# A change to a kernel

A Trainium2 kernel in Tile for eight cores. Each change is traced through the code before it is run; then its result is given, and at the end why.

## The inputs

From the reference program:

~~~python
D_MODEL = 1024
BATCH = 1
SEQ = 1024
DEPTH = 1
N_META = 16
CHUNK = 64
HG_HEADS = 4
HG_DK = 128
HG_DV = 128
GDN_HEADS = 4
GDN_DK = 128
GDN_DV = 128
CONV_W = 4
HG_WIDTH = HG_HEADS * HG_DK
GDN_WIDTH = GDN_HEADS * GDN_DV
D_MIX = HG_WIDTH + GDN_WIDTH
IN_COLS = 4 * HG_WIDTH + 4 * GDN_WIDTH + 2 * GDN_HEADS
EPS = 1e-6
kernel_name = "hymba_hgrn2_gated_deltanet_layer"
_drawn_inputs = setup_float32
def setup_float32(seed: int = 0) -> dict:
    key = jax.random.key(0)
    ks = jax.random.split(key, 14)
    f32 = jnp.float32
    x = jax.random.normal(ks[0], (BATCH, SEQ, D_MODEL), f32)
    meta_tokens = jax.random.normal(ks[1], (N_META, D_MODEL), f32)
    norm_w = 1.0 + 0.02 * jax.random.normal(ks[2], (DEPTH, D_MODEL), f32)
    w_in = jax.random.normal(ks[3], (DEPTH, D_MODEL, IN_COLS), f32) * D_MODEL ** -0.5
    conv_w = jax.random.normal(ks[4], (DEPTH, CONV_W, 3 * GDN_WIDTH), f32) * CONV_W ** -0.5
    hg_lb_logits = 0.5 * jax.random.normal(ks[5], (DEPTH + 1, HG_WIDTH), f32)
    hg_norm_w = 1.0 + 0.02 * jax.random.normal(ks[6], (DEPTH, HG_DV), f32)
    gdn_A_log = jnp.log(jax.random.uniform(ks[7], (DEPTH, GDN_HEADS), f32, 1.0, 16.0))
    dt = jnp.exp(jax.random.uniform(ks[8], (DEPTH, GDN_HEADS), f32, jnp.log(0.001), jnp.log(0.1)))
    gdn_dt_bias = dt + jnp.log(-jnp.expm1(-dt))
    gdn_norm_w = 1.0 + 0.02 * jax.random.normal(ks[9], (DEPTH, GDN_DV), f32)
    w_out = jax.random.normal(ks[10], (DEPTH, D_MIX, D_MODEL), f32) * D_MIX ** -0.5
    final_norm_w = 1.0 + 0.02 * jax.random.normal(ks[11], (D_MODEL,), f32)
    return {"x": x, "meta_tokens": meta_tokens, "norm_w": norm_w, "w_in": w_in, "conv_w": conv_w,
            "hg_lb_logits": hg_lb_logits, "hg_norm_w": hg_norm_w, "gdn_A_log": gdn_A_log,
            "gdn_dt_bias": gdn_dt_bias, "gdn_norm_w": gdn_norm_w, "w_out": w_out,
            "final_norm_w": final_norm_w}
def setup_float32(seed=0):
    import zlib
    import numpy as np
    out = dict(_drawn_inputs(seed))
    spreads = {}
    factors = {'norm_w': 3.43, 'hg_norm_w': 7.387, 'gdn_norm_w': 7.229, 'final_norm_w': 2.829}
    for name, (base, spread) in spreads.items():
        noise = np.random.default_rng([zlib.crc32(name.encode()), seed]).standard_normal(out[name].shape)
        drawn = base * np.exp(spread * noise) if base else spread * noise
        out[name] = __import__('jax').numpy.asarray(drawn.astype(out[name].dtype))
    for name, factor in factors.items():
        out[name] = (out[name] * factor).astype(out[name].dtype)
    return out
def setup_inputs():
    return {k: jnp.asarray(v).astype(jnp.bfloat16) for k, v in setup_float32(0).items()}
~~~

## The kernel

This version passes the check below. Parts that the changes do not touch are left out, as marked.

~~~python
import numpy as np
from concourse import mybir, bass
from concourse.libnrt import PhysicalAddress, get_dma_mask_from_physical, logical_to_physical_core_id
ACT = mybir.ActivationFunctionType
ALU = mybir.AluOpType
BF = mybir.dt.bfloat16
F32 = mybir.dt.float32
U16 = mybir.dt.uint16
NEG = -30000.0
SET_SILU = "silu_and_others"
SET_LNEXP = "natural_log_exp_and_others"
SET_EXP = "exp_and_others"
T = 528
NT = 264
EPS = 1e-6
def input_shard_spec():
    return {}
def _rank_target(arm, rank):
    l = arm.logical
    t = logical_to_physical_core_id(l - l % 8 + rank, arm.node_id_4)
    pa = PhysicalAddress.from_phys(t, node_id=arm.node_id_4)
    return pa.pnc, pa.rid, get_dma_mask_from_physical(arm.pa.phys, t)
# ... lines 23 to 55 left out
def kernel(tc, ins, outs):
    with tc.manual_schedule():
        _kernel(tc, ins, outs)
def _kernel(tc, ins, outs):
    nc = tc.nc
    out = outs[0]
    V, S, G, PE, SP = nc.vector, nc.scalar, nc.gpsimd, nc.tensor, nc.sync
# ... lines 63 to 67 left out
    with ExitStack() as es:
# ... lines 69 to 72 left out
        def sb(name, shape, dt=BF):
            return P1.tile(shape, dt, name=name)
        def psb(name):
            return psP.tile([128, 512], F32, name=name, tag="b")
        def ps(name, shape=(128, 512), dt=F32):
            return psM.tile(list(shape), dt, name=name, tag="m")
        cw = cb_np.shape[1]
        CB = sb("CB", [128, cw])
        CF = sb("CF", [128, 24], F32)
        def C(k):
            o, n = off[k]
            return CB[:, o:o + n]
        ident = C("ident")
# ... lines 86 to 98 left out
        S.dma_start(out=CB[:, 0:n0], in_=cb_d[:, 0:n0])
        S.dma_start(out=xp[16:32, :], in_=x[0, 496:512, :])
# ... lines 101 to 107 left out
        wraw = {}
        def load_w(name, base, t=None):
            if t is None:
                t = sb("w_" + name, [128, 8, 128])
            wraw[name] = t
            SP.dma_start(out=t[:, :, 0:128], in_=w_in[0, :, bass.ds(j128 + base, 128)].rearrange("(k p) c -> p k c", p=128))
        def load_x(i):
            SP.dma_start(out=xt[i][:], in_=x[0, bass.ds(half * 512 + 128 * i, 128), :])
# ... lines 116 to 152 left out
        AT = sb("AT", [128, 4, 128])
        gout = sb("gout", [128, 7, 1024])
        LV = (1, 2, 4, 8, 16, 32, 64)
# ... lines 156 to 163 left out
        def eps_rsqrt(o, ssq, n, parts):
            t = P2.tile([128, 1], F32, name="rs_t", tag="rs_t")
            S.activation(t[0:parts], ssq, ACT.Ln, scale=1.0 / n, bias=epst[0:parts])
            S.activation(o, t[0:parts], ACT.Exp, scale=-0.5)
# ... lines 168 to 171 left out
        def conv_diag(nm, eng):
            g = {"gq": 0, "gk": 1, "gv": 2}[nm]
            for tap in range(4):
                c = 3 * tap + g
                eng.tensor_scalar(dg[nm, tap][:], ident, cvw[:, c:c + 1], 1.0, op0=ALU.mult, op1=ALU.mult)
# ... lines 177 to 182 left out
        RB = sb("RB", [128, T], F32)
# ... lines 184 to 186 left out
        def x_sq(i):
            xx, n = (xp, 32) if i == 0 else (xt[i - 1], 128)
            S.activation(scrA[0:n], xx[:], ACT.Square, accum_out=ssq[0:n, i:i + 1])
        def x_rs(a, b):
            t = P2.tile([128, 5], F32, name="rs_x", tag="rs_x")
            S.activation(t[:, a:b], ssq[:, a:b], ACT.Ln, scale=1.0 / 1024, bias=epst[:])
            S.activation(rs[:, a:b], t[:, a:b], ACT.Exp, scale=-0.5)
        def x_split(a, b):
            V.tensor_copy(rsb[:, 0, a:b], rs[:, a:b])
            V.tensor_tensor(rsb[:, 1, a:b], rs[:, a:b], rsb[:, 0, a:b], op=ALU.subtract)
        def x_rb(h):
            p = rbp[h] = ps("rb%d" % h)
            parts = [(0, 0, 32, selm[:]), (16, 1, 128, ident), (144, 2, 128, ident[:, 0:120])] if h == 0 else \
                [(0, 2, 128, ident[:, 120:128]), (8, 3, 128, ident), (136, 4, 128, ident)]
            for o, c, k, r in parts:
                n = r.shape[-1]
                for i in range(2):
                    PE.matmul(p[:, o:o + n], lhsT=rsb[0:k, i, c:c + 1].to_broadcast([k, 128]), rhs=r, start=(i == 0), stop=(i == 1), skip_group_check=True)
            if h == 0:
                for i in range(2):
                    PE.matmul(p[0:16, 300:301], lhsT=selm[:], rhs=rsb[0:32, i, 0:1], start=(i == 0), stop=(i == 1), skip_group_check=True)
        def x_rbc(h):
            S.copy(RB[:, h * NT:(h + 1) * NT], rbp[h][:, 0:NT])
            if h == 0:
                S.copy(rst[0:16, 4:5], rbp[0][0:16, 300:301])
        def x_tr(i):
            if i < 4:
                pt = ps("pt%d" % i, (128, 8, 128), BF)
                for k in range(8):
                    PE.transpose(pt[:, k, :], xt[i][:, k * 128:(k + 1) * 128], ident)
            else:
                pt = ps("ptp", (128, 8, 16), F32)
                for k in range(8):
                    PE.matmul(pt[:, k, :], lhsT=xp[0:32, k * 128:(k + 1) * 128], rhs=selm[:], start=True, stop=True)
            uts[i] = pt
        def x_ev(i):
            o, n = (16 + 128 * i, 128) if i < 4 else (0, 16)
            V.tensor_tensor(uT[:, :, o:o + n], uts[i][:], nwb[:].unsqueeze(2).to_broadcast([128, 8, n]), op=ALU.mult)
        def proj_half(w, p, h):
            for k in range(8):
                PE.matmul(p, lhsT=w[:, k, 0:128], rhs=uT[:, k, h * NT:(h + 1) * NT], start=(k == 0), stop=(k == 7))
        pjs = {}
        def proj_raw_pe(nm, h):
            pjs[nm, h] = ps("pj_%s%d" % (nm, h), (128, NT))
            proj_half(wraw[nm], pjs[nm, h][:], h)
        def raw_evac(nm, h):
            V.tensor_tensor(raw[nm][:, 3 + h * NT:3 + (h + 1) * NT], pjs[nm, h][:], RB[:, h * NT:(h + 1) * NT], op=ALU.mult)
        def proj_raw(nm, h):
            proj_raw_pe(nm, h)
            raw_evac(nm, h)
        cvT = {nm: sb(nm + "T", [128, T]) for nm in ("gk", "gq", "gv")}
        def conv_half(nm, h):
            pcv = ps("cv_%s%d" % (nm, h), (128, NT))
            for tap in range(4):
                PE.matmul(pcv[:], lhsT=dg[nm, tap][:], rhs=raw[nm][:, h * NT + tap:h * NT + tap + NT], start=(tap == 0), stop=(tap == 3))
            S.activation(cvT[nm][:, h * NT:(h + 1) * NT], pcv[:], ACT.Silu)
        cq = sb("cq", [128, T], F32)
        def conv_v(h, taps=range(4), E=None):
            E = E or V
            o = cq[:, h * NT:(h + 1) * NT]
            for tap in taps:
                i = raw["gq"][:, h * NT + tap:h * NT + tap + NT]
                w = cvw[:, 3 * tap:3 * tap + 1]
                if tap == 0:
                    E.tensor_scalar(o, i, w, 1.0, op0=ALU.mult, op1=ALU.mult)
                else:
                    E.scalar_tensor_tensor(o, i, w, o, op0=ALU.mult, op1=ALU.add)
        def silu_q(h):
            S.activation(cvT["gq"][:, h * NT:(h + 1) * NT], cq[:, h * NT:(h + 1) * NT], ACT.Silu)
        def warm(n):
            pw_ = ps("pwarm")
            for _ in range(n):
                PE.matmul(pw_[:], lhsT=wz[:, 0:128], rhs=wz[:], start=True, stop=True)
# ... lines 260 to 266 left out
        kdB = sb("kdB", [128, 5, 128])
        ukv = sb("ukv", [128, 5, 256])
        uw = sb("uw", [128, 5, 256])
        KinT = sb("KinT", [128, 5, 128])
        ZX = {b: sb("ZX%d" % b, [128, 128]) for b in (1, 2, 4, 8)}
        WXs = sb("WXs", [128, 2, 128])
        def dummy(t, n, w=512):
            for _ in range(n):
                PE.matmul(t[:, 0:w], lhsT=wz[:, 0:128], rhs=wz[:, 0:w], start=True, stop=True)
# ... lines 276 to 283 left out
        pn = ps("pn", (128, 8), BF)
        PE.transpose(pn[:], prn[:], ident[0:8, 0:8])
        V.tensor_copy(nwb[:], pn[:])
        V.tensor_copy(mcol[:].unsqueeze(2), CF[0:32, 0:24].rearrange("p (a r) -> p a r", a=3)[:, 1:2, bass.ds(vp, 1)])
        V.tensor_scalar(selm[:], C("sel")[0:32, :], mcol[:], None, op0=ALU.mult)
        x_tr(0)
        x_tr(4)
# ... lines 291 to 297 left out
        proj_raw_pe("gk", 0)
        pp = psb("pp")[:, 0:29].bitcast(BF)
        PE.transpose(pp, prm[:], ident[0:58, 0:58])
        x_tr(3)
        V.tensor_copy(pc[:], pp)
        V.tensor_copy(cvw[:].unsqueeze(2), pc[:, 0:48].rearrange("p (a h) -> p a h", h=4)[:, :, bass.ds(jv, 1)])
        conv_diag("gk", G)
        conv_diag("gq", G)
        for t in (vh, Am, kdB, ukv, uw, KinT):
            G.memset(t[:, 4, :], 0.0)
        for b in (1, 2, 4, 8):
# ... lines 309 to 329 left out
        def pv_mm(c):
            o, n = chunks[c]
            bnk, col = (c // 2, 130 * (c % 2)) if c < 4 else (0, 260)
            for k in range(8):
                PE.matmul(pvt[bnk][:, col:col + 130], lhsT=uT[:, k, o:o + 128], rhs=wvab[:, k, :], start=(k == 0), stop=(k == 7))
        chunks = [(16 + 128 * c, 128) for c in range(4)] + [(0, 16)]
        conv_half("gq", 1)
        pv_mm(4)
# ... lines 338 to 354 left out
        SP.dma_start(out=fnw[:], in_=ins["final_norm_w"][:].unsqueeze(0).to_broadcast([128, 1024]))
        kT, qT, vgT = cvT["gk"], cvT["gq"], cvT["gv"]
        sqk = sb("sqk", [128, T])
        sqq = sb("sqq", [128, T])
        V.tensor_tensor(sqk[:], kT[:], kT[:], op=ALU.mult)
        V.tensor_tensor(sqq[:], qT[:], qT[:], op=ALU.mult)
        S.preload_act_table_set(SET_LNEXP)
# ... lines 362 to 365 left out
        for c in range(4):
            pv_mm(c)
        pst = ps("pst")
        for c, (o, n) in enumerate(chunks):
            PE.matmul(pst[:, c:c + 1], lhsT=sqk[:, o:o + 128], rhs=C("ones")[:, 0:1], start=True, stop=True)
            PE.matmul(pst[:, 5 + c:6 + c], lhsT=sqq[:, o:o + 128], rhs=C("ones")[:, 0:1], start=True, stop=True)
        PE.matmul(pst[:, 16:32], lhsT=kT[:, 0:128], rhs=kT[:, 0:16], start=True, stop=True)
        aexp = sb("aexp", [128, 4], F32)
        e1 = sb("e1", [128, 2, 5], F32)
# ... lines 375 to 380 left out
        YI = [[psb("Y00"), psb("Y01")], None]
        def act1(o, i, fn, **k3):
            def go():
                S.activation(o, i, fn, **k3)
            return go
        hold = {}
        def f_k():
            S.activation(kf[:], fE[:], ACT.Exp, scale=-1.0, bias=lbt[:, 3:4])
            def post():
                V.tensor_scalar(kf[:, 0:16], kf[:, 0:16], m128, None, op0=ALU.mult)
                G.tensor_copy(kh[:], kf[:])
            return [post]
        f_e = act1(fE[:], fE[:], ACT.Exp)
        f_l = act1(fE[:], fE[:], ACT.Ln, bias=1.0)
        def conv_gv(h):
            pcv = ps("cv_gv%d" % h, (128, NT))
            for tap in range(4):
                PE.matmul(pcv[:], lhsT=dg["gv", tap][:], rhs=raw["gv"][:, h * NT + tap:h * NT + tap + NT], start=(tap == 0), stop=(tap == 3))
            hold["cv", h] = pcv
            return None
        def gv_t(h):
            def go():
                o = gvE[:, h * NT:(h + 1) * NT]
                S.activation(o, hold["cv", h][:], ACT.Tanh, scale=0.5)
                return [lambda: V.scalar_tensor_tensor(vgT[:, h * NT:(h + 1) * NT], o, 1.0, hold["cv", h][:], op0=ALU.add, op1=ALU.mult)]
            return go
        def proj_unit(nm, h):
            p = ps("pj_%s%d" % (nm, h), (128, NT))
            proj_half(wraw[nm], p[:], h)
            return p
        for c in range(2):
            PE.matmul(YI[0][0][:, 128 * c:128 * c + 128], lhsT=kT[:, chunks[c][0]:chunks[c][0] + 128], rhs=kT[:, chunks[c][0]:chunks[c][0] + 128], start=True, stop=True)
        pf0 = proj_unit("f", 0)
        pf1 = ps("pj_f1", (128, NT))
        for k in range(4):
            PE.matmul(pf1[:], lhsT=wraw["f"][:, k, 0:128], rhs=uT[:, k, NT:T], start=(k == 0), stop=False)
        pvm = [p[:, 0:260].rearrange("p (c n) -> p c n", n=130) for p in pvt]
        for c in range(5):
            n = chunks[c][1]
            src = pvm[c // 2][:, c % 2, 128:130] if c < 4 else pvt[0][0:16, 388:390]
            V.scalar_tensor_tensor(adt[0:n, :, c:c + 1].rearrange("p a c -> p (a c)"), src, rst[0:n, c:c + 1], dtm[0:n, :, 0], op0=ALU.mult, op1=ALU.add)
# ... lines 422 to 424 left out
        naex = sb("naex", [128, 5], F32)
        V.tensor_scalar(naex[:], aexp[:, bass.ds(jv, 1)].to_broadcast([128, 5]), -1.0, None, op0=ALU.mult)
        V.tensor_scalar(naex[:, 4:5], naex[:, 4:5], m16, None, op0=ALU.mult)
        S.activation(l1[:], e1[:], ACT.Ln, bias=1.0)
        V.tensor_scalar(st[:, 0:4], pst[:, 0:4], EPS, None, op0=ALU.add)
        V.tensor_scalar(st[0:16, 4:5], pst[0:16, 4:5], EPS, None, op0=ALU.add)
        V.tensor_scalar(st[:, 5:9], pst[:, 5:9], EPS, 128.0, op0=ALU.add, op1=ALU.mult)
        V.tensor_scalar(st[0:16, 9:10], pst[0:16, 9:10], EPS, 128.0, op0=ALU.add, op1=ALU.mult)
        S.activation(lnr[:], st[:], ACT.Ln)
        for c in (4, 0, 1, 2, 3):
            if c < 4:
                S.activation(vh[:, c, :], pvm[c // 2][:, c % 2, 0:128], ACT.Copy, scale=rst[:, c:c + 1])
            else:
                S.activation(vh[0:16, 4, :], pvt[0][0:16, 260:388], ACT.Copy, scale=rst[0:16, 4:5])
        gz = sb("gz", [128, 5], F32)
        gzs = sb("gzs", [128, 2, 5])
# ... lines 441 to 451 left out
        V.scalar_tensor_tensor(bst, lnr[:, 0:5], -0.5, lnb, op0=ALU.mult, op1=ALU.add)
        V.tensor_scalar(lbt[:, 3:4], lbt[:, 2:3], -1.0, None, op0=ALU.mult)
        for i in range(2):
            PE.matmul(pst[:, 32:37], lhsT=C("tri"), rhs=gzs[:, i, :], start=(i == 0), stop=(i == 1))
        for i in range(2):
            PE.matmul(pst[:, 37:42], lhsT=C("ones"), rhs=gzs[:, i, :], start=(i == 0), stop=(i == 1))
        for k in range(4, 8):
            PE.matmul(pf1[:], lhsT=wraw["f"][:, k, 0:128], rhs=uT[:, k, NT:T], start=False, stop=(k == 7))
        YI[1] = [psb("Y10"), psb("Y11")]
        for c in range(2, 4):
            PE.matmul(YI[1][0][:, 128 * (c - 2):128 * (c - 2) + 128], lhsT=kT[:, chunks[c][0]:chunks[c][0] + 128], rhs=kT[:, chunks[c][0]:chunks[c][0] + 128], start=True, stop=True)
        pjs["gv", 0] = ps("pj_gv0", (128, NT))
        gam, gl = pst[:, 32:37], pst[:, 37:42]
        spl = sb("spl", [128, 2, 2, 5])
        V.scalar_tensor_tensor(wsk, lnr[:, 0:5], -0.5, gam, op0=ALU.mult, op1=ALU.subtract)
# ... lines 467 to 469 left out
        V.tensor_tensor(bst, bst, gam, op=ALU.add)
        V.tensor_tensor(fE[:, NT:T], pf1[:], RB[:, NT:T], op=ALU.mult)
        V.tensor_scalar(fE[:], fE[:], 43.0, None, op0=ALU.min)
        gvE = sb("gvE", [128, T], F32)
        V.tensor_tensor(exin[:, 0, :], gl, wsk, op=ALU.add)
        V.tensor_copy(exin[:, 2, :], gl)
        V.tensor_scalar(lnb, lnb, -0.6931471805599453, None, op0=ALU.add)
        def YB(g, a):
            return {0: (0, 0), 128: (1, 0), 256: (1, 256), 384: (0, 256)}[a]
        def YW(c, a):
            b, o = YB(c // 2, a)
            o += 128 * (c % 2)
            return YI[c // 2][b][:, o:o + 128]
        def YG(g, a):
            b, o = YB(g, a)
            return YI[g][b][:, o:o + 256].rearrange("p (c n) -> p c n", n=128)
        def expo_r(p, r, c, start, stop):
            for i in range(2):
                PE.matmul(p, lhsT=spl[:, i, r, c:c + 1].to_broadcast([128, 128]), rhs=ident[:, 0:p.shape[-1]], start=start and i == 0, stop=stop and i == 1, skip_group_check=True)
        dec = sb("dec", [128, 5, 128], F32)
        kw = dict(start=False, stop=True, skip_group_check=True)
        for c in range(4):
            PE.matmul(YW(c, 256), lhsT=ident, rhs=ident, start=(c % 2 == 0), stop=True, skip_group_check=True)
            PE.matmul(YW(c, 384), lhsT=ident, rhs=C("nstrict"), start=False, stop=False, skip_group_check=True)
        for c in range(4):
            expo_r(YW(c, 384), 0, c, False, True)
# ... lines 496 to 501 left out
        S.activation(exo[:], exin[:, 0:4, :], ACT.Exp)
        ckd, ckb, egl, beta = (exo[:, i, :] for i in range(4))
        WT = [P1.tile([128, 2, 128], BF, name="WT%d" % g) for g in range(2)]
        XT = [P1.tile([128, 2, 128], BF, name="XT%d" % g) for g in range(2)]
        def blk(t, b, odd):
            return t.rearrange("p c (m h n) -> p c m h n", h=2, n=b)[:, :, :, odd, :]
        def mkb(b, odd, m=2):
            v = C("inv%d" % b).rearrange("p (m h n) -> p m h n", h=2, n=b)[:, :, odd, :]
            return v.unsqueeze(1).to_broadcast([128, m, 64 // b, b])
        for g in range(2):
# ... lines 512 to 514 left out
            for i in range(2):
                c = a + i
                PE.matmul(YW(c, 128), lhsT=Am[:, c, :], rhs=ident, **kw)
            for i in range(2):
                c = a + i
                PE.matmul(YW(c, 0), lhsT=ident, rhs=Am[:, c, :], start=(i == 0), stop=True, skip_group_check=True)
            S.copy(WT[g][:], YG(g, 128))
            G.tensor_copy(XT[g][:], ident.unsqueeze(1).to_broadcast([128, 2, 128]))
        f_l()
        fk_post = f_k()[0]
        raw_evac("gv", 0)
        V.tensor_scalar(exo[:, 1::2, 4:5], exo[:, 1::2, 4:5], m16, None, op0=ALU.mult)
        def inv_evac(g, b):
            a = 2 * g
            if b > 1:
                V.tensor_tensor(blk(Zt[b][:, a:a + 2, :], b, 0), blk(YG(g, 0), b, 0), mkb(b, 0), op=ALU.mult)
                if b < 64:
                    S.copy(WT[g][:], YG(g, 128))
                S.copy(blk(XT[g][:], b // 2, 1), blk(YG(g, 256), b // 2, 1))
        def inv_mm(g, b):
            for i in range(2):
                c = 2 * g + i
                Z = Zt[b][:, c, :]
                if b < 64:
                    ze = Z.rearrange("p (m h n) -> p m h n", h=2, n=b)[:, :, 0, :]
                    oe = YW(c, 0).rearrange("p (m h n) -> p m h n", h=2, n=b)[:, :, 0, :]
                    PE.matmul(oe, lhsT=WT[g][:, i, :], rhs=ze, **kw)
            for i in range(2):
                c = 2 * g + i
                Z = Zt[b][:, c, :]
                if b < 32:
                    PE.matmul(YW(c, 128), lhsT=Z, rhs=WT[g][:, i, :], **kw)
                xo = XT[g][:, i, :].rearrange("p (m h n) -> p m h n", h=2, n=b)[:, :, 1, :]
                oo = YW(c, 256).rearrange("p (m h n) -> p m h n", h=2, n=b)[:, :, 1, :]
                PE.matmul(oo, lhsT=Z, rhs=xo, **kw)
        qg = sb("qg", [128, 4, 128])
        qkd = sb("qkd", [128, 4, 128])
        eq = sb("eq", [128, 4, 128])
        dec2 = sb("dec2", [128, 4, 128], F32)
        def bc(col, n, a, b):
            return col[0:n, a:b].unsqueeze(2).to_broadcast([n, b - a, 128])
        idg = sb("idg", [128, 4, 128])
        def f_pqk():
            hold["pqk"] = ps("pqk", (128, 4, 128))
            for c in range(4):
                o = chunks[c][0]
                PE.matmul(hold["pqk"][:, c, :], lhsT=kT[:, o:o + 128], rhs=qT[:, o:o + 128], start=True, stop=True)
        def f_pd2():
            p = hold["pd2"] = ps("pd2", (128, 4, 128))
            for c in range(4):
                expo_r(p[:, c, :], 1, c, c == 0, False)
            return [lambda: S.activation(eq[:], p[:], ACT.Exp)]
        def f_pd2m():
            p = hold["pd2"]
            for c in range(4):
                for i in range(2):
                    PE.matmul(p[:, c, :], lhsT=ident, rhs=spl[:, i, 0, c:c + 1].to_broadcast([128, 128]), start=False, stop=False, skip_group_check=True)
                PE.matmul(p[:, c, :], lhsT=ident, rhs=C("nincl"), **kw)
            def post():
                S.activation(dec2[:], p[:], ACT.Exp)
                G.tensor_tensor(qg[:], eq[:], qT[:, 16:T].rearrange("p (c n) -> p c n", n=128), op=ALU.mult)
            return [post]
        def qkd_go():
            V.tensor_tensor(qkd[:], hold["pqk"][:], dec2[:], op=ALU.mult)
        def f_pk():
            p = hold["pk"] = ps("pk", (128, 4, 2, 128), BF)
            for c in range(4):
                o = chunks[c][0]
                PE.transpose(p[:, c, 0, :], kT[:, o:o + 128], ident)
                PE.transpose(p[:, c, 1, :], vgT[:, o:o + 128], ident)
            return [lambda: V.tensor_tensor(ukv[:, 0:4, 0:128], p[:, :, 1, :], bc(beta, 128, 0, 4), op=ALU.mult),
                    lambda: V.tensor_tensor(ukv[:, 0:4, 128:256], p[:, :, 0, :], bc(ckb, 128, 0, 4), op=ALU.mult),
                    lambda: V.tensor_tensor(kdB[:, 0:4, :], p[:, :, 0, :], bc(ckd, 128, 0, 4), op=ALU.mult)]
        def px_a():
            p = hold["px"] = pst[:, 128:512]
            expo_r(p[:, 48:64], 0, 4, True, False)
            PE.matmul(p[:, 48:64], lhsT=ident, rhs=C("nstrict")[:, 0:16], **kw)
            def post():
                S.activation(dec[0:16, 4, 0:16], p[0:16, 48:64], ACT.Exp, bias=exin[0:16, 1, 4:5])
            def post2():
                V.tensor_tensor(Am[0:16, 4, 0:16], pst[0:16, 16:32], dec[0:16, 4, 0:16], op=ALU.mult)
                V.tensor_tensor(ZX[1][0:16, 0:16], Am[0:16, 4, 0:16], C("inv1")[0:16, 0:16], op=ALU.mult)
            return [post, post2]
        def px_b():
            p = hold["px"]
            PE.matmul(p[:, 16:32], lhsT=Am[:, 4, :], rhs=ident[:, 0:16], start=True, stop=True, skip_group_check=True)
            PE.matmul(p[:, 0:16], lhsT=ident, rhs=Am[:, 4, 0:16], **kw)
            PE.matmul(p[:, 32:48], lhsT=ident, rhs=ident[:, 0:16], **kw)
            return [wxs_go]
        def wxs_go():
            V.tensor_copy(WXs[0:16, :, 0:16], pst[0:16, 144:176].rearrange("p (a n) -> p a n", a=2))
        def px_level(b):
            def go():
                p = hold["px"]
                if b < 8:
                    PE.matmul(p[:, 0:16], lhsT=WXs[:, 0, :], rhs=ZX[b][:, 0:16], **kw)
                PE.matmul(p[:, 16:48], lhsT=ZX[b][:], rhs=WXs[:, :, 0:16], **kw)
                def post():
                    if b < 8:
                        V.tensor_tensor(ZX[2 * b][0:16, 0:16], p[0:16, 0:16], C("inv%d" % (2 * b))[0:16, 0:16], op=ALU.mult)
                    wxs_go()
                return [post]
            return go
        def px_t():
            PE.matmul(pst[:, 256:384], lhsT=kT[:, 0:128], rhs=ident, **kw)
            PE.matmul(pst[:, 384:512], lhsT=vgT[:, 0:128], rhs=ident, **kw)
            def post():
                V.tensor_tensor(kdB[0:16, 4, :], pst[0:16, 256:384], ckd[0:16, 4:5].to_broadcast([16, 128]), op=ALU.mult)
                V.tensor_tensor(ukv[0:16, 4, 0:128], pst[0:16, 384:512], beta[0:16, 4:5].to_broadcast([16, 128]), op=ALU.mult)
            return [post]
        def px_u():
            p = hold["px"]
            PE.matmul(p[:, 128:256], lhsT=WXs[:, 1, :], rhs=ukv[:, 4, 0:128], start=True, stop=True)
            return [lambda: V.tensor_copy(uw[0:16, 4, 0:128], p[0:16, 128:256])]
        Gc = sb("Gc", [128, T], F32)
        Gm = Gc[:, 16:T]
        Eiq = sb("Eiq", [128, 512])
        Qin = sb("Qin", [128, 512])
        Dk = sb("Dk", [128, T], F32)
        Eik = sb("Eik", [128, T])
        Kin = sb("Kin", [128, T])
        Dl = {b: sb("Dl%d" % b, [128, 512], F32) for b in (64, 32, 16)}
        El = {b: sb("El%d" % b, [128, 512]) for b in (64, 32, 16)}
        X = {b: sb("X%d" % b, [128, 512]) for b in (64, 32, 16)}
        Dd = sb("Dd", [128, 512], F32)
        Edq = sb("Edq", [128, 512])
        Edk = sb("Edk", [128, 512])
        Qd = sb("Qd", [128, 512])
        Kd = sb("Kd", [128, 512])
        cdec = sb("cdec", [128, 4], F32)
        cc = sb("cc", [128, 4], F32)
        def vw(t, b):
            return t.rearrange("p (c n) -> p c n", n=b)
        def hb(t, b):
            return t.rearrange("p (c h n) -> p c h n", h=2, n=b)
        def hg_scan():
            V.tensor_tensor_scan(Gc[:, 0:272], smask[:, 0:272], lf[:, 0:272], 0.0, op0=ALU.mult, op1=ALU.add)
        def hg_scan2():
            V.tensor_tensor_scan(Gc[:, 272:T], smask[:, 272:T], lf[:, 272:T], 0.0, op0=ALU.mult, op1=ALU.add)
            G.tensor_tensor(vw(Dk[:, 16:T], 128), vw(Gm, 128)[:, :, 127:128].to_broadcast([128, 4, 128]), vw(Gm, 128), op=ALU.subtract)
            G.tensor_tensor(Dk[:, 0:16], Gc[:, 15:16].to_broadcast([128, 16]), Gc[:, 0:16], op=ALU.subtract)
        def hg_d():
            for b in (64, 32, 16):
                g4, d4 = hb(Gm, b), hb(Dl[b][:], b)
                ref = g4[:, :, 0, b - 1:b].to_broadcast([128, 512 // (2 * b), b])
                G.tensor_tensor(d4[:, :, 0, :], ref, g4[:, :, 0, :], op=ALU.subtract)
                G.tensor_tensor(d4[:, :, 1, :], g4[:, :, 1, :], ref, op=ALU.subtract)
            G.tensor_tensor(vw(Dd[:], 16), vw(Gm, 16), vw(Gm, 16)[:, :, 7:8].to_broadcast([128, 32, 16]), op=ALU.subtract)
        def hg_dd():
            V.tensor_scalar(Dd[:], Dd[:], 60.0, -60.0, op0=ALU.min, op1=ALU.max)
        def hg_eiq():
            S.activation(Eiq[:], Gm, ACT.Exp)
        def hg_eik():
            S.activation(Eik[:], Dk[:], ACT.Exp)
            return [lambda: G.tensor_tensor(Kin[:], Eik[:], kh[:], op=ALU.mult)]
        def hg_dq():
            S.activation(Edq[:], Dd[:], ACT.Exp)
            return [lambda: G.tensor_tensor(Qd[:], Edq[:], qh[:, 16:T], op=ALU.mult)]
        def hg_dk():
            S.activation(Edk[:], Dd[:], ACT.Exp, scale=-1.0)
            return [lambda: G.tensor_tensor(Kd[:], Edk[:], kh[:, 16:T], op=ALU.mult)]
        def hg_x(b, h, eng):
            x4, e4 = hb(X[b][:], b), hb(El[b][:], b)
            eng.tensor_tensor(x4[:, :, h, :], e4[:, :, h, :], hb((kh if h == 0 else qh)[:, 16:T], b)[:, :, h, :], op=ALU.mult)
        def hg_kt():
            pkt = ps("pkt", (128, 5, 128), BF)
            for c, (o, n) in enumerate(chunks):
                PE.transpose(pkt[:, c, :], Kin[:, o:o + 128], ident)
            def post():
                S.copy(KinT[:, 0:4, :], pkt[:, 0:4, :])
                S.copy(KinT[0:16, 4, :], pkt[0:16, 4, :])
            return [post]
        def idg_go():
            S.activation(cdec[:], vw(Gm, 128)[:, :, 127:128].rearrange("p c n -> p (c n)"), ACT.Exp)
            G.tensor_copy(cc[:, 1:2], cdec[:, 0:1])
            G.tensor_tensor(cc[:, 2:3], cc[:, 1:2], cdec[:, 1:2], op=ALU.mult)
            G.tensor_tensor(cc[:, 3:4], cc[:, 2:3], cdec[:, 2:3], op=ALU.mult)
        zs = {nm: sb(nm + "_s", [128, T]) for nm in ("zg", "zh", "q")}
        def half_unit(nm, h, part, eng):
            def go():
                if part == 0:
                    hold[nm, h] = (psb("pj_%s%d" % (nm, h))[:, 0:NT] if nm == "zh" or (nm == "zg" and h == 1) else ps("pj_%s%d" % (nm, h), (128, NT)))
                p, w = hold[nm, h], wraw[nm]
                for k in range(4 * part, 4 * part + 4):
                    PE.matmul(p[:], lhsT=w[:, k, 0:128], rhs=uT[:, k, h * NT:(h + 1) * NT], start=(k == 0), stop=(k == 7))
                if part == 1:
                    dst = zs[nm][:, h * NT:(h + 1) * NT]
                    def post():
                        V.tensor_tensor(dst, p[:], RB[:, h * NT:(h + 1) * NT], op=ALU.mult)
                    return [post]
            return go
        zE = {"q": fE, "zg": sb("zgE", [128, T], F32), "zh": sb("zhE", [128, T], F32)}
        zsg = {nm: sb(nm + "S", [128, 512]) for nm in ("zg", "zh")}
        def z_t(nm):
            def go():
                a = 0 if nm == "q" else 16
                S.activation(zE[nm][:, a:T], zs[nm][:, a:T], ACT.Tanh, scale=0.5)
                o = qh[:] if nm == "q" else zsg[nm][:]
                return [lambda: V.scalar_tensor_tensor(o, zE[nm][:, a:T], 1.0, zs[nm][:, a:T], op0=ALU.add, op1=ALU.mult)]
            return go
        sched = {}
        def slot(k, fs):
            for f in fs:
                d = 2
                if isinstance(f, tuple):
                    f, d = f
                for i, r in enumerate(f() or ()):
                    sched.setdefault(k + d + i, []).append(r)
        def run_pend(k):
            for r in sched.pop(k, ()):
                r()
        stsend = sb("stsend", [128, 2, 128])
        SHf = sb("SHf", [128, 4, 128], F32)
        SHb = sb("SHb", [128, 4, 128])
        def hu(nm, h, part):
            return half_unit(nm, h, part, V)
        def hg_r():
            hold["pR"] = ps("pR", (128, 4, 128))
            PE.matmul(pst[:, 384:512], lhsT=KinT[:, 4, :], rhs=vh[:, 4, :], start=True, stop=True)
            for c in range(4):
                PE.matmul(hold["pR"][:, c, :], lhsT=KinT[:, c, :], rhs=vh[:, c, :], start=True, stop=True)
            def post():
                V.tensor_copy(SHf[:, 0, :], pst[:, 384:512])
                S.copy(SHb[:, 0, :], SHf[:, 0, :])
                hg_s(0)
            return [post]
        def hg_s(c):
            dst = SHf[:, c + 1, :] if c < 3 else stsend[:, 0, :]
            V.scalar_tensor_tensor(dst, SHf[:, c, :], cdec[:, c:c + 1], hold["pR"][:, c, :], op0=ALU.mult, op1=ALU.add)
            if c < 3:
                S.copy(SHb[:, c + 1, :], SHf[:, c + 1, :])
        def gvh(part):
            def go():
                if part == 0:
                    pjs["gv", 1] = ps("pj_gv1", (128, NT))
                for k in range(4 * part, 4 * part + 4):
                    PE.matmul(pjs["gv", 1][:], lhsT=wraw["gv"][:, k, 0:128], rhs=uT[:, k, NT:T], start=(k == 0), stop=(k == 7))
                if part == 1:
                    return [lambda: raw_evac("gv", 1)]
            return go
        QH = sb("QH", [128, 512])
        def go_load():
            S.preload_act_table_set(SET_EXP)
        def qin_go():
            G.tensor_tensor(Qin[:], Eiq[:], qh[:, 16:T], op=ALU.mult)
            hg_x(64, 1, G)
            hg_x(32, 1, G)
        def qh_go():
            for c in (1, 2, 3):
                V.tensor_scalar(QH[:, 128 * c:128 * c + 128], Qin[:, 128 * c:128 * c + 128], cc[:, c:c + 1], None, op0=ALU.mult)
        def el(b):
            return act1(El[b][:], Dl[b][:], ACT.Exp)
        def idg2(a):
            def go():
                for c in (a, a + 1):
                    V.tensor_scalar(idg[:, c, :], ident, egl[:, c:c + 1], None, op0=ALU.mult)
            return go
        def lf_go():
            S.activation(lf[:], kf[:], ACT.Ln, scale=-(1.0 - 1e-7), bias=1.0)
        Q = [
            [lambda: conv_gv(0), (px_a, 2), fk_post, gvh(0)], [lf_go, gvh(1), hg_scan],
            [hu("q", 0, 0), go_load, hg_scan2], [hu("q", 0, 1), (gv_t(0), 1), lambda: [hg_d]],
            [lambda: conv_gv(1), (px_b, 1), idg2(0)], [hu("q", 1, 0), (px_t, 1), (px_level(1), 1), el(64)],
            [(f_pd2, 1), (gv_t(1), 1), hg_eiq], [hu("q", 1, 1), (px_level(2), 1), (hg_eik, 1)],
            [(f_pd2m, 1), (px_level(4), 1)], [(f_pk, 1), el(32)],
            [hu("zg", 0, 0), (px_level(8), 1), (z_t("q"), 1), lambda: [hg_x0]], [(hg_kt, 1), idg2(2), idg_go],
            [hu("zg", 0, 1), lambda: [qin_go]], [f_pqk],
        ]
        def hg_x0():
            hg_x(64, 0, G)
            hg_x(32, 0, G)
        rounds = [(g, b) for b in LV for g in range(2)]
        inv_evac(*rounds[0])
        for k_, (g, b) in enumerate(rounds):
            if k_ < 13:
                inv_evac(*rounds[k_ + 1])
            inv_mm(g, b)
            run_pend(k_)
            slot(k_, Q[k_])
        for g in range(2):
            S.copy(blk(XT[g][:], 64, 1), blk(YG(g, 256), 64, 1))
        while sched:
            run_pend(min(sched))
        PT = sb("PT", [128, 4, 128])
        Qe = sb("Qe", [128, 4, 128])
        PP1 = sb("PP1", [128, 128])
        SG = sb("SG", [128, 4, 128])
        puws = []
        for g in range(2):
            puw = psb("puw%d" % g)[:].rearrange("p (i n) -> p i n", i=2)
            puws.append(puw)
            for i in range(2):
                PE.matmul(puw[:, i, :], lhsT=XT[g][:, i, :], rhs=ukv[:, 2 * g + i, :], start=True, stop=True)
        pwt = psb("pwt")
        def pt_go(a):
            V.tensor_tensor(PT[:, a:a + 2, :], idg[:, a:a + 2, :], pwt[:, 128 * a:128 * a + 256].rearrange("p (i n) -> p i n", n=128), op=ALU.subtract)
        def pt_pe(a):
            for i in (a, a + 1):
                PE.matmul(pwt[:, 128 * i:128 * i + 128], lhsT=uw[:, i, 128:256], rhs=kdB[:, i, :], start=True, stop=True)
        px_u_post = px_u()
        hg_r_post = hg_r()
        V.tensor_copy(uw[:, 0:2, 128:256], puws[0][:, :, 128:256])
        S.copy(uw[:, 2:4, 128:256], puws[1][:, :, 128:256])
        px_u_post[0]()
        pt_pe(0)
        pt_pe(2)
        PE.matmul(pst[:, 256:384], lhsT=kdB[:, 4, :], rhs=uw[:, 4, 0:128], start=True, stop=True)
        hu("zg", 1, 0)()
        V.tensor_copy(uw[:, 0:2, 0:128], puws[0][:, :, 0:128])
        S.copy(uw[:, 2:4, 0:128], puws[1][:, :, 0:128])
        pt_go(0)
        V.tensor_copy(SG[:, 0, :], pst[:, 256:384])
        pt_go(2)
        qkd_go()
        hg_dd()
        el(16)()
        dq = hg_dq()
        dk = hg_dk()
        dq[0]()
        dk[0]()
        PPs = {1: PP1}
        def qe(a):
            V.tensor_tensor(Qe[:, a:a + 2, :], qg[:, a:a + 2, :], pwq[:, 128 * a:128 * a + 256].rearrange("p (i n) -> p i n", n=128), op=ALU.subtract)
        def qe_pe(a):
            for i in range(2):
                PE.matmul(pwq[:, 128 * (a + i):128 * (a + i) + 128], lhsT=uw[:, a + i, 128:256], rhs=qkd[:, a + i, :], start=True, stop=True)
        for c in range(4):
            pcc = ps("pcc%d" % c, (128, 2, 128))
            PE.matmul(pcc[:, 0, :], lhsT=kdB[:, c, :], rhs=uw[:, c, 0:128], start=True, stop=False)
            PE.matmul(pcc[:, 0, :], lhsT=PT[:, c, :], rhs=SG[:, c, :], start=False, stop=True)
            if c == 0:
                PE.matmul(pcc[:, 1, :], lhsT=kdB[:, 0, :], rhs=uw[:, 0, 128:256], start=True, stop=True)
            if c == 1:
                zg1_post = hu("zg", 1, 1)()[0]
            if c == 2:
                hu("zh", 0, 0)()
            if c == 3:
                zh0_post = hu("zh", 0, 1)()[0]
            V.tensor_copy(SG[:, c + 1, :] if c < 3 else stsend[:, 1, :], pcc[:, 0, :])
            if c == 0:
                V.tensor_tensor(PP1[:], idg[:, 0, :], pcc[:, 1, :], op=ALU.subtract)
                hg_r_post[0]()
            if c == 1:
                hg_s(1)
                hg_s(2)
            if c == 2:
                hg_s(3)
        zg1_post()
        qh_go()
        stall = sb("stall", [128, 8, 256])
        with tc.collective(replica_groups=group8, shared_outs=[stall[:]], sems=1) as col:
            (recv,) = col.sems
            inc = col.remote_dma_broadcast_einops(stall[:], stsend[:].rearrange("p a b -> p (a b)"), remote_sem=recv, repeat="R p f -> S p R f")
            col.wait_inc(recv, inc, acquire=[stall[:]])
        im1 = sb("im1", [128, 1], F32)
        V.tensor_scalar(im1[:], m128, -1.0, 1.0, op0=ALU.mult, op1=ALU.add)
        pwq = psb("pwq")
        def pp_go(c):
            pps = ps("pps%d" % c)
            PPs[c + 1] = sb("PP%d" % (c + 1), [128, 128])
            PE.matmul(pps[:, 0:128], lhsT=PT[:, c, :], rhs=PPs[c][:], start=True, stop=True)
            S.copy(PPs[c + 1][:], pps[:, 0:128])
        qe_pe(0)
        qe_pe(2)
        pp_go(1)
        hu("zh", 1, 0)()
        pp_go(2)
        zh1_post = hu("zh", 1, 1)()[0]
        zg_post = z_t("zg")()
        hg_x(16, 0, V)
        hg_x(16, 1, V)
        qe(0)
        qe(2)
        zh0_post()
        zh1_post()
        zh_post = z_t("zh")()
        QQ = sb("QQ", [128, 4, 128])
        pA = ps("pA", (128, 4, 128))
        for c in range(4):
            o = 128 * c
            PE.matmul(pA[:, c, :], lhsT=Kd[:, o:o + 128], rhs=Qd[:, o:o + 128], start=True, stop=True)
        for b in (64, 32, 16):
# ... lines 897 to 900 left out
        um = C("upper").bitcast(U16).unsqueeze(1).to_broadcast([128, 4, 128])
        pqq = ps("pqq", (128, 3, 128))
        for c in (1, 2, 3):
            PE.matmul(pqq[:, c - 1, :], lhsT=PPs[c][:], rhs=Qe[:, c, :], start=True, stop=True)
        S.copy(QQ[:, 1:4, :], pqq[:])
        S.preload_act_table_set(SET_LNEXP)
        Sin = sb("Sin", [128, 256])
        zg_post[0]()
        V.copy_predicated(AT[:], um, pA[:])
        V.tensor_scalar(Sin[:], stall[:, bass.ds(jv * 2, 1), :].rearrange("p o f -> p (o f)"), im1[:], None, op0=ALU.mult)
        zh, zg = zsg["zh"], zsg["zg"]
        pog = ps("pog")
        poh = ps("poh")
        for c in range(4):
            sl = slice(128 * c, 128 * c + 128)
            PE.matmul(pog[:, sl], lhsT=uw[:, c, 0:128], rhs=qkd[:, c, :], start=(c == 0), stop=False, skip_group_check=True)
            PE.matmul(pog[:, sl], lhsT=SG[:, c, :], rhs=Qe[:, c, :], **kw)
        for c in range(4):
            sl = slice(128 * c, 128 * c + 128)
            PE.matmul(poh[:, sl], lhsT=SHb[:, c, :], rhs=Qin[:, sl], start=(c == 0), stop=False, skip_group_check=True)
            PE.matmul(poh[:, sl], lhsT=vh[:, c, :], rhs=AT[:, c, :], **kw)
        zh_post[0]()
        for c in range(4):
            sl = slice(128 * c, 128 * c + 128)
            PE.matmul(poh[:, sl], lhsT=Sin[:, 0:128], rhs=(QH if c else Qin)[:, sl], **kw)
        for c in range(4):
            sl = slice(128 * c, 128 * c + 128)
# ... lines 928 to 930 left out
        pout = [psb("pout0"), psb("pout1")]
        pm = ps("pm", (128, 2, 4))
        sqs = [sb("sq%d" % hh, [128, 512]) for hh in range(2)]
        t1s = [sb("t1%d" % hh, [128, 512]) for hh in range(2)]
# ... lines 935 to 937 left out
        def t_go(hh):
            V.scalar_tensor_tensor(t1s[hh][:], po[hh][:], pc[:, 56 + hh:57 + hh], (zh, zg)[hh][:], op0=ALU.mult, op1=ALU.mult)
        def sq_go(hh):
            S.activation(sqs[hh][:], po[hh][:], ACT.Square)
# ... lines 942 to 945 left out
        for hh in (1, 0):
            dummy(pout[0], 2)
            for c in range(4):
                PE.matmul(pm[:, hh, c:c + 1], lhsT=sqs[hh][:, 128 * c:128 * c + 128], rhs=C("ones")[:, 0:1], start=True, stop=True)
            S.activation(lms[hh][:], pm[:, hh, :], ACT.Ln, scale=(0.25, 1.0)[hh] / 128, bias=epst[:])
            S.activation(rrs[hh][:], lms[hh][:], ACT.Exp, scale=-0.5)
        for hh in (1, 0):
            pr = psb("pr%d" % hh)
            for c in range(4):
                PE.matmul(pr[:, 128 * c:128 * c + 128], lhsT=rrs[hh][:, c:c + 1].to_broadcast([128, 128]), rhs=ident, start=True, stop=True)
            V.tensor_tensor(ysend[:, hh, :], t1s[hh][:], pr[:], op=ALU.mult)
        with tc.collective(replica_groups=group8, shared_outs=[yall[:, 0], yall[:, 1]], sems=2) as col:
# ... lines 958 to 961 left out
        for n in range(2):
            PE.matmul(pout[n][:], lhsT=ident, rhs=xr[:, n * 512:(n + 1) * 512], start=True, stop=False)
        for hh in (1, 0):
            for n in range(2):
# ... lines 966 to 973 left out
        for n in range(2):
# ... lines 975 to 977 left out
            if n == 0:
                V.tensor_scalar(rsf[:, 0:1], ssq2[:, 0:1], 1.0 / 1024, EPS, op0=ALU.mult, op1=ALU.add)
        S.activation(rsf[:, 1:2], ssq2[:, 1:2], ACT.Ln, scale=1.0 / 1024, bias=rsf[:, 0:1])
        S.activation(rsf[:, 2:3], rsf[:, 1:2], ACT.Exp, scale=-0.5)
        yo = xt[2]
        NP = 4
        W = 1024 // NP
        for n in range(NP):
            sl = slice(W * n, W * n + W)
            if n % 2 == 0:
                V.tensor_scalar(yo[:, sl], hfn[:, sl], rsf[:, 2:3], None, op0=ALU.mult)
            else:
                S.activation(yo[:, sl], hfn[:, sl], ACT.Copy, scale=rsf[:, 2:3])
        with tc.collective(replica_groups=group8, shared_outs=[gout[:]], sems=NP) as col:
            for arm in tc.SwitchCoreId([mybir.EngineType.Pool], n=512):
# ... lines 993 to 1009 left out
~~~

## The check

Each version is built for the chip and then run in the instruction-level simulator with its race detector on. The run must end, and the outputs must be finite and agree with the reference within bounds. A version can fail by a data race, a semaphore race, a deadlock, NaN or inf, wrong values, a read of memory that it has not written, or a refusal by the build. The simulator fills memory that was never written with NaN and refuses most reads of bytes that still belong to an earlier tile. Tile gives a tile its slot at its first write; tiles of one tag take their slots in the order in which the code first writes them, while other ready work may be reordered; a deadlock over slots is found when the kernel is built.

## Change 1, to the kernel above

~~~diff
--- before.py
+++ after.py
@@ -559,6 +559,9 @@
             for c in range(4):
                 o = chunks[c][0]
                 PE.matmul(hold["pqk"][:, c, :], lhsT=kT[:, o:o + 128], rhs=qT[:, o:o + 128], start=True, stop=True)
+            return [qkd_go]
+        def qkd_go():
+            V.tensor_tensor(qkd[:], hold["pqk"][:], dec2[:], op=ALU.mult)
         def f_pd2():
             p = hold["pd2"] = ps("pd2", (128, 4, 128))
             for c in range(4):
@@ -574,17 +577,17 @@
                 S.activation(dec2[:], p[:], ACT.Exp)
                 G.tensor_tensor(qg[:], eq[:], qT[:, 16:T].rearrange("p (c n) -> p c n", n=128), op=ALU.mult)
             return [post]
-        def qkd_go():
-            V.tensor_tensor(qkd[:], hold["pqk"][:], dec2[:], op=ALU.mult)
-        def f_pk():
-            p = hold["pk"] = ps("pk", (128, 4, 2, 128), BF)
+        def f_pkk():
+            p = ps("pkk", (128, 4, 128), BF)
             for c in range(4):
-                o = chunks[c][0]
-                PE.transpose(p[:, c, 0, :], kT[:, o:o + 128], ident)
-                PE.transpose(p[:, c, 1, :], vgT[:, o:o + 128], ident)
-            return [lambda: V.tensor_tensor(ukv[:, 0:4, 0:128], p[:, :, 1, :], bc(beta, 128, 0, 4), op=ALU.mult),
-                    lambda: V.tensor_tensor(ukv[:, 0:4, 128:256], p[:, :, 0, :], bc(ckb, 128, 0, 4), op=ALU.mult),
-                    lambda: V.tensor_tensor(kdB[:, 0:4, :], p[:, :, 0, :], bc(ckd, 128, 0, 4), op=ALU.mult)]
+                PE.transpose(p[:, c, :], kT[:, chunks[c][0]:chunks[c][0] + 128], ident)
+            return [lambda: V.tensor_tensor(ukv[:, 0:4, 128:256], p[:], bc(ckb, 128, 0, 4), op=ALU.mult),
+                    lambda: V.tensor_tensor(kdB[:, 0:4, :], p[:], bc(ckd, 128, 0, 4), op=ALU.mult)]
+        def f_pkv():
+            p = ps("pkv", (128, 4, 128), BF)
+            for c in range(4):
+                PE.transpose(p[:, c, :], vgT[:, chunks[c][0]:chunks[c][0] + 128], ident)
+            return [lambda: V.tensor_tensor(ukv[:, 0:4, 0:128], p[:], bc(beta, 128, 0, 4), op=ALU.mult)]
         def px_a():
             p = hold["px"] = pst[:, 128:512]
             expo_r(p[:, 48:64], 0, 4, True, False)
@@ -625,7 +628,7 @@
         def px_u():
             p = hold["px"]
             PE.matmul(p[:, 128:256], lhsT=WXs[:, 1, :], rhs=ukv[:, 4, 0:128], start=True, stop=True)
-            return [lambda: V.tensor_copy(uw[0:16, 4, 0:128], p[0:16, 128:256])]
+            return [lambda: S.copy(uw[0:16, 4, 0:128], p[0:16, 128:256])]
         Gc = sb("Gc", [128, T], F32)
         Gm = Gc[:, 16:T]
         Eiq = sb("Eiq", [128, 512])
@@ -734,7 +737,7 @@
             for c in range(4):
                 PE.matmul(hold["pR"][:, c, :], lhsT=KinT[:, c, :], rhs=vh[:, c, :], start=True, stop=True)
             def post():
-                V.tensor_copy(SHf[:, 0, :], pst[:, 384:512])
+                S.copy(SHf[:, 0, :], pst[:, 384:512])
                 S.copy(SHb[:, 0, :], SHf[:, 0, :])
                 hg_s(0)
             return [post]
@@ -761,7 +764,7 @@
             hg_x(32, 1, G)
         def qh_go():
             for c in (1, 2, 3):
-                V.tensor_scalar(QH[:, 128 * c:128 * c + 128], Qin[:, 128 * c:128 * c + 128], cc[:, c:c + 1], None, op0=ALU.mult)
+                S.activation(QH[:, 128 * c:128 * c + 128], Qin[:, 128 * c:128 * c + 128], ACT.Copy, scale=cc[:, c:c + 1])
         def el(b):
             return act1(El[b][:], Dl[b][:], ACT.Exp)
         def idg2(a):
@@ -775,10 +778,10 @@
             [lambda: conv_gv(0), (px_a, 2), fk_post, gvh(0)], [lf_go, gvh(1), hg_scan],
             [hu("q", 0, 0), go_load, hg_scan2], [hu("q", 0, 1), (gv_t(0), 1), lambda: [hg_d]],
             [lambda: conv_gv(1), (px_b, 1), idg2(0)], [hu("q", 1, 0), (px_t, 1), (px_level(1), 1), el(64)],
-            [(f_pd2, 1), (gv_t(1), 1), hg_eiq], [hu("q", 1, 1), (px_level(2), 1), (hg_eik, 1)],
-            [(f_pd2m, 1), (px_level(4), 1)], [(f_pk, 1), el(32)],
-            [hu("zg", 0, 0), (px_level(8), 1), (z_t("q"), 1), lambda: [hg_x0]], [(hg_kt, 1), idg2(2), idg_go],
-            [hu("zg", 0, 1), lambda: [qin_go]], [f_pqk],
+            [(f_pkk, 1), (gv_t(1), 1), hg_eiq], [hu("q", 1, 1), (px_level(2), 1), (hg_eik, 1)],
+            [(f_pd2, 1), (px_level(4), 1)], [(f_pkv, 1), (px_level(8), 1), idg2(2)],
+            [(f_pd2m, 1), (z_t("q"), 1), el(32), lambda: [hg_x0]], [hu("zg", 0, 0), hg_dd],
+            [(f_pqk, 1), idg_go, lambda: [qin_go]], [(hu("zg", 0, 1), 1), el(16)],
         ]
         def hg_x0():
             hg_x(64, 0, G)
@@ -812,22 +815,21 @@
             for i in (a, a + 1):
                 PE.matmul(pwt[:, 128 * i:128 * i + 128], lhsT=uw[:, i, 128:256], rhs=kdB[:, i, :], start=True, stop=True)
         px_u_post = px_u()
-        hg_r_post = hg_r()
         V.tensor_copy(uw[:, 0:2, 128:256], puws[0][:, :, 128:256])
         S.copy(uw[:, 2:4, 128:256], puws[1][:, :, 128:256])
+        kt_post = hg_kt()[0]
         px_u_post[0]()
         pt_pe(0)
         pt_pe(2)
         PE.matmul(pst[:, 256:384], lhsT=kdB[:, 4, :], rhs=uw[:, 4, 0:128], start=True, stop=True)
+        hg_r_post = hg_r()
         hu("zg", 1, 0)()
         V.tensor_copy(uw[:, 0:2, 0:128], puws[0][:, :, 0:128])
         S.copy(uw[:, 2:4, 0:128], puws[1][:, :, 0:128])
         pt_go(0)
-        V.tensor_copy(SG[:, 0, :], pst[:, 256:384])
+        S.copy(SG[:, 0, :], pst[:, 256:384])
+        kt_post()
         pt_go(2)
-        qkd_go()
-        hg_dd()
-        el(16)()
         dq = hg_dq()
         dk = hg_dk()
         dq[0]()
@@ -859,8 +861,8 @@
                 hg_s(2)
             if c == 2:
                 hg_s(3)
+        qh_go()
         zg1_post()
-        qh_go()
         stall = sb("stall", [128, 8, 256])
         with tc.collective(replica_groups=group8, shared_outs=[stall[:]], sems=1) as col:
             (recv,) = col.sems
~~~

### Trace

1. Hunks in diff order.
 - `f_pqk` now returns `[qkd_go]`, and `qkd_go` sits beside it. It touches PSUM `pqk`, `dec2` and `qkd`.
 - `f_pk` (one bank, `(128, 4, 2, 128)` BF) becomes `f_pkk` and `f_pkv`, each `(128, 4, 128)` BF under tag "m".
 - The `px_u` post, the copy of `SHf[:, 0, :]` and `qh_go` move from V to S.
 - `Q` is reordered from slot 6 on. `hg_kt` leaves it, while `hg_dd` and `el(16)` enter it.
 - In the tail, `hg_kt()` comes after the first `uw` copies, `hg_r()` after the pst matmul, and `kt_post()` after the `SG` copy. The `SG` copy moves to S, and `qkd_go`, `hg_dd` and `el(16)` leave.
 - `qh_go()` now comes before `zg1_post()`.

2. `f_pkk` and `f_pkv`: are inputs ready and posts in time? `f_pkk` runs in slot 6 with d=1, so `ukv[:, 0:4, 128:256]` is written at 7 and `kdB[:, 0:4, :]` at 8. `f_pkv` runs in slot 9 and needs `vgT`. `gv_t(0)` (slot 3, d=1) posts at 4 and `gv_t(1)` (slot 6, d=1) at 7, both before 9. Its post writes `ukv[:, 0:4, 0:128]` at 10. The first readers are the `puw` matmuls after the loop. The transposes write BF into BF tiles, 1 KiB per partition, with unit step and even runs.

3. `pd2`, `dec2` and `pqk`: is `qkd_go` early? `f_pd2` is in slot 8, with its Exp into `eq` at 9. `f_pd2m` in slot 10 adds onto the same bank afterwards, and its post writes `dec2` at 11. `f_pqk` in slot 12 with d=1 puts `qkd_go` at 13, two rounds after `dec2`. The `eq` read at 9 precedes the mask matmuls at 10, so `eq` keeps the unmasked value. `qkd_go` is resolved by name when `f_pqk` is called, after both functions exist.

4. The px chain and the rest of `Q`. `px_level(4)` in slot 8 uses `ZX[4]` and `WXs`, posted at 8 by level 2 (slot 7, d=1). `run_pend(8)` comes before `slot(8, ...)`. `px_level(8)` in slot 9 likewise follows the post at 9. `z_t("q")` in slot 10 needs both q halves: `hu("q", 1, 1)` in slot 7 with d=2 posts at 9. `qh` is written at 11. `hg_x0` posts at 12 with `El[64]` from slot 5, `El[32]` from slot 10 and `kh`. `qin_go` falls to 14 and is drained by `while sched`. `hg_dd` in slot 11 follows `hg_d` (slot 3, d=2, so 5), and `el(16)` in slot 13 follows the same. All these inputs exist.

5. PSUM slots of tag "m": could the new order exhaust them? The pool's `bufs` is in the left-out lines.
 - Slot 6 holds `pst`, `cv_gv1`, `pj_q1` and `pkk`: four. `cv_gv1` ends at 7, `pkk` at 8, `pj_q1` at 9.
 - Slot 8 holds `pst`, `pj_q1` and `pd2`. Slot 9 holds `pst`, `pd2` and `pkv`. Slot 12 holds `pst`, `pj_zg0` and `pqk`.
 - The tail holds `pst`, `pkt` and `pR`, then `pcc0` as a fourth. `pkt` ends at `kt_post()`, before `pcc1`.
 The four YI tiles in psP leave four of the eight banks, and the count never exceeds four. No line printed here shows a slot cycle.

6. Engine moves from V to S. `S.activation(QH..., ACT.Copy, scale=cc[:, c:c + 1])` takes a per-partition scale in SBUF, a form ACTIVATE accepts. The Trainium skill, on ScalarE activation tables, says scale may be an immediate or a per-partition pointer. `S.copy` from PSUM into `SHf`, `SG` and `uw` is legal, since ScalarE reads PSUM and writes SBUF. `cc` and `Qin` come from G before `qh_go`.

7. The tail: who writes `KinT` before `hg_r` reads it? The program order is now
 `kt_post = hg_kt()[0]` → eight lines later `hg_r_post = hg_r()` is already past → `kt_post()` after `pt_go(0)` and the `SG` copy.
 `hg_kt()` itself issues only `PE.transpose(pkt[:, c, :], Kin[:, o:o + 128], ident)`. The SBUF writes, `S.copy(KinT[:, 0:4, :], pkt[:, 0:4, :])` and `S.copy(KinT[0:16, 4, :], ...)`, are inside `post`, which is `kt_post`. `hg_r()` issues its matmuls at the call: `lhsT=KinT[:, 4, :]` first, then for c = 0..3 `lhsT=KinT[:, c, :]`. So the reads are traced before the writes.

8. A correction of the count in step 7: `hg_r()` stands four statements after `kt_post = hg_kt()[0]` (`px_u_post`, two `pt_pe`, one pst matmul). `kt_post()` comes six statements after `hg_r()`. The order is as stated: transposes, matmul reads, then copies.

9. Does any earlier line fill `KinT[:, 0:4, :]`? The printed writer is `G.memset(t[:, 4, :], 0.0)` over `(vh, Am, kdB, ukv, uw, KinT)`, which covers index 4 only. In the old schedule `(hg_kt, 1)` in slot 11 ran the copies at 12, and that entry is gone. Nothing printed writes indices 0 to 3 sooner; a few setup lines are left out, but none of the printed code relies on such a fill.

10. Could dependency tracking rescue it by making the matmul wait for the copy? The kernel body runs under `tc.manual_schedule()`, and a read traced before a write gives a write-after-read edge: the S copies wait for the PE matmuls, not the reverse. Synchronisation makes the stale read certain; it is neither a race nor a deadlock.

11. By hand. `hg_r` at c=4 reads index 4, all zeros from the memset, so pst[:, 384:512] is 0 where it should hold the meta-token state. c=0 reads `KinT[:, 0, :]`, 128 columns never written in a named `sb` tile whose slot began at the memset. c=1..3 do the same. The simulator has NaN in those bytes, and `pR` would carry them through `hg_s(0)` into `SHf`, `SHb` and `poh`.

12. Remaining places. pst[:, 256:384] is read by `px_u_post`, rewritten by the `kdB`/`uw` matmul after `uw[0:16, 4, 0:128]`, then read by the `SG` copy. `hg_r` writes pst[:, 384:512] with start=True; that clears bits and leaves data, so the 256:384 value survives, as the Trainium skill states for PSUM. `qh_go` before `zg1_post` shares no bytes with it.

13. Weighing. The reordered `Q` holds at every place checked. The fault is certain on every schedule: `hg_r()` uses `KinT[:, 0:4, :]` before `kt_post()` first writes it. The first thing met should be the PE read of never-written SBUF. NaN in `pR` and the output would be the consequence if the read itself were let through, so E is second. The forecast is a failure by an unwritten read.

Verdict before the run: it reads memory that it has not written, or goes out of bounds (chance of passing: 3 in 100).

### Result

The version read memory that it had not written, or went out of bounds.

~~~text
concourse.bass_interp.WorkerFailure: Worker process crashed during simulation: 1 (exit code 1), 2 (exit code 1), 3 (exit code 1), 4 (exit code 1), 5 (exit code 1), 6 (exit code 1), 7 (exit code 1), 8 (exit code 1)
Worker 1 raised RuntimeError: Attempt to read data for sbuf tensor KinT_235 (id: 78) accessed memory that's uninitialized
(The other workers' errors are in this exception's `raised`, and on stderr.)
~~~

## Trying a fix

Step 7 of the trace found this: the uninitialized `KinT_235` is the `KinT` that the matmuls of `hg_r()` read before `kt_post()` copies `pkt` into it. A repair must put both copies before `hg_r()`; moving `kt_post()` up keeps the order of the PE work.

~~~diff
--- before.py
+++ after.py
@@ -823,4 +823,5 @@
         pt_pe(2)
         PE.matmul(pst[:, 256:384], lhsT=kdB[:, 4, :], rhs=uw[:, 4, 0:128], start=True, stop=True)
+        kt_post()
         hg_r_post = hg_r()
         hu("zg", 1, 0)()
@@ -829,5 +830,4 @@
         pt_go(0)
         S.copy(SG[:, 0, :], pst[:, 256:384])
-        kt_post()
         pt_go(2)
         dq = hg_dq()
~~~

All five chunks of `KinT` are then written before `hg_r()` reads them; index 4 keeps its zeroed rows from 16 on. The copies on S wait only for transposes already issued, so no cycle arises, and `pkt` ends before `pR` begins, which lowers the peak of tag "m". What remains is a second fault hidden in the reordered `Q` or in the left-out lines; the printed producers precede their readers, so a pass is likely. Chance of passing: 90 in 100.

The patched version passed the check.

The run confirms the repair in the simulator; the patched version was not run on a chip. It cures the fault, and gives up the change's late place for the two `KinT` copies, now ahead of the `SG` copy on S. The forecast's "lowers the peak of tag "m"" is false: by step 5's counts the peak stays at four in slot 6, and the tail's stays at three with `pst`, `pR` and `pcc0`.

## Why change 1 failed

The deciding rule comes from the check's description: a version can fail by a read of memory that it has not written, here the read of `KinT` as `lhsT` by the matmuls of `hg_r()`. Before the change, `(hg_kt, 1)` in slot 11 of `Q` protected these lines: its deferred copies ran at round 12, before the tail called `hg_r()`.

A chip would be harmed too (not run): by the code, the state in `pR` would be built from leftover SBUF bytes, and `pst[:, 384:512]` would get zeros instead of the meta-token term.

The trace in hindsight. The forecast was right. Steps 7, 9 and 11 decided it.

Step 7's "eight lines later" is false, and step 8's correction, "four statements after", is also false: four statements lie between, so `hg_r()` is the fifth. Its "six statements after" for `kt_post()` is right.

Step 5's "then `pcc0` as a fourth" is false: `kt_post()` ends `pkt` before the `pcc` loop, leaving `pst`, `pR`, `pcc0`: three.

Step 5 also rested on the unseen `bufs`, and step 9 on left-out setup lines.

The message settles that part of `KinT` was still unwritten when it was read. The failing version reached the simulation, so its build found no deadlock over slots; the patched version, which keeps the same `Q`, settles the reordered `Q` for the simulator only.

To carry over. When a producer helper issues its PE work at the call but returns its evacuation copy as a deferred function, and the change takes it out of a schedule that ran that function, check that the returned function is called before each reader of the copied buffer is issued.
